# A change to a kernel

A Trainium2 kernel in raw Bass. Each change is traced through the code before it is run; then its result is given, and at the end why.

## The inputs

From the reference program:

~~~python
D_MODEL = 1024
BATCH = 1
SEQ = 2048
DEPTH = 1
MEM_LEN = 256
SB_HEADS = 4
SB_HEAD_DIM = 128
SB_WIDTH = SB_HEADS * SB_HEAD_DIM
Q_BLOCK = 128
POOL_WINDOWS = (2, 4, 8, 16)
POOL_GROUPS = 4
POOL_GROUP_DIM = 128
POOL_WIDTH = POOL_GROUPS * POOL_GROUP_DIM
LRU_BLOCKS = 8
LRU_BLOCK_DIM = 64
LRU_WIDTH = LRU_BLOCKS * LRU_BLOCK_DIM
CONV_WIDTH = 4
LRU_C = 8.0
XA_HEADS = 4
XA_HEAD_DIM = 128
XA_WIDTH = XA_HEADS * XA_HEAD_DIM
N_BRANCH = 4
BRANCH_WIDTH = 512
DN_ALPHA = (2 * DEPTH) ** 0.25
DN_BETA = (8 * DEPTH) ** -0.25
LN_EPS = 1e-5
SPLIT_SIZES = (SB_WIDTH, SB_WIDTH, SB_WIDTH, SB_WIDTH, POOL_WIDTH, POOL_WIDTH, LRU_WIDTH, LRU_WIDTH, XA_WIDTH, XA_WIDTH, N_BRANCH * D_MODEL)
IN_WIDTH = 10 * 512 + N_BRANCH * D_MODEL
kernel_name = 'hybrid_stickbreak_pool_rglru_memxattn'
_drawn_inputs = setup_inputs
def setup_inputs(seed: int = 0) -> dict:
    key = jax.random.key(seed)
    ks = jax.random.split(key, 20)
    f32 = jnp.float32
    nrm = lambda k, shape, fan_in, mult=1.0: jax.random.normal(k, shape, f32) * (fan_in ** -0.5) * mult
    x = jax.random.normal(ks[0], (BATCH, SEQ, D_MODEL), f32)
    mem = jax.random.normal(ks[1], (BATCH, MEM_LEN, D_MODEL), f32)
    w_in = nrm(ks[2], (DEPTH, D_MODEL, IN_WIDTH), D_MODEL)
    w_pool = nrm(ks[3], (DEPTH, POOL_GROUPS, POOL_GROUP_DIM, POOL_GROUP_DIM), POOL_GROUP_DIM)
    pool_scale = 1.0 + 0.02 * jax.random.normal(ks[4], (DEPTH, POOL_WIDTH), f32)
    conv_w = nrm(ks[5], (DEPTH, CONV_WIDTH, LRU_WIDTH), CONV_WIDTH)
    conv_b = 0.01 * jax.random.normal(ks[6], (DEPTH, LRU_WIDTH), f32)
    w_rg = nrm(ks[7], (DEPTH, LRU_BLOCKS, LRU_BLOCK_DIM, LRU_BLOCK_DIM), LRU_BLOCK_DIM)
    b_rg = 0.01 * jax.random.normal(ks[8], (DEPTH, LRU_WIDTH), f32)
    w_ig = nrm(ks[9], (DEPTH, LRU_BLOCKS, LRU_BLOCK_DIM, LRU_BLOCK_DIM), LRU_BLOCK_DIM)
    b_ig = 0.01 * jax.random.normal(ks[10], (DEPTH, LRU_WIDTH), f32)
    a_c = jax.random.uniform(ks[11], (DEPTH, LRU_WIDTH), f32, minval=0.9, maxval=0.999)
    sig = a_c ** (1.0 / LRU_C)
    lru_L = jnp.log(sig) - jnp.log1p(-sig)
    w_mem_kv = nrm(ks[12], (DEPTH, D_MODEL, 2 * XA_WIDTH), D_MODEL)
    w_branch = nrm(ks[13], (DEPTH, N_BRANCH, BRANCH_WIDTH, D_MODEL), BRANCH_WIDTH, DN_BETA)
    w_out = nrm(ks[14], (DEPTH, D_MODEL, D_MODEL), D_MODEL, DN_BETA)
    ln_g = 1.0 + 0.02 * jax.random.normal(ks[15], (DEPTH, D_MODEL), f32)
    ln_b = 0.02 * jax.random.normal(ks[16], (DEPTH, D_MODEL), f32)
    return {'x': x, 'mem': mem, 'w_in': w_in, 'w_pool': w_pool, 'pool_scale': pool_scale,
            'conv_w': conv_w, 'conv_b': conv_b, 'w_rg': w_rg, 'b_rg': b_rg, 'w_ig': w_ig, 'b_ig': b_ig,
            'lru_L': lru_L, 'w_mem_kv': w_mem_kv, 'w_branch': w_branch, 'w_out': w_out,
            'ln_g': ln_g, 'ln_b': ln_b}
def setup_inputs(seed=0):
    import zlib
    import numpy as np
    out = dict(_drawn_inputs(seed))
    spreads = {}
    factors = {'mem': 6.048,
     'pool_scale': 200.0,
     'conv_b': 200.0,
     'b_rg': 200.0,
     'b_ig': 200.0,
     'w_mem_kv': 5.701,
     'ln_g': 23.431,
     'ln_b': 23.421,
     'conv_w': 25.984,
     'w_rg': 64.0,
     'w_ig': 37.592,
     'lru_L': 44.536}
    for name, (base, spread) in spreads.items():
        noise = np.random.default_rng([zlib.crc32(name.encode()), seed]).standard_normal(out[name].shape)
        drawn = base * np.exp(spread * noise) if base else spread * noise
        out[name] = __import__('jax').numpy.asarray(drawn.astype(out[name].dtype))
    for name, factor in factors.items():
        out[name] = (out[name] * factor).astype(out[name].dtype)
    return out
~~~

## The kernel

This version passes the check below. Parts that the changes do not touch are left out, as marked.

~~~python
from contextlib import ExitStack
import concourse.bass as bass
from concourse import mybir
F32 = mybir.dt.float32
F32R = mybir.dt.float32r
ALU = mybir.AluOpType
ACT = mybir.ActivationFunctionType
AX_X = mybir.AxisListType.X
P = 128
SEQ = 2048
D = 1024
MEM = 256
HALVES = 2
T = SEQ // HALVES
C = 512
# ... lines 16 to 47 left out
PLAIN = {B11: (0, 0), B11 + 1: (2, 0), B21: (4, 0), B21 + 1: (6, 0), B22: (4, 1), B22 + 1: (6, 1)}
PLACE = (0, 1, 2, 3, 8, 9, 4, 5, 6, 7, 10, 11, 12, 13)
SUM_ORDER = ((T1, T1 + 1, T3, T3 + 1, T2, T2 + 1, T4, T4 + 1), (T3, T3 + 1, T1, T1 + 1, T2, T2 + 1, T4, T4 + 1))
# ... lines 51 to 57 stand in the diff
LEAD = 4
def wait_if(engine, semaphore, count):
    if count > 0:
        engine.wait_ge(semaphore, count)
def steps_of(half):
    out = []
    for c in range(NC):
        own = half * NC + c
        for k in range(own, -1, -1):
            for j in range(BLOCKS):
                out.append((c, k, j, C - P * (j + 1) if k == own else 0, k == own, k == 0))
    return out
STEPS = [steps_of(h) for h in range(HALVES)]
NS = [len(s) for s in STEPS]
ENDS = [[max(i for i, step in enumerate(s) if step[0] == c) for c in range(NC)] for s in STEPS]
ND = NC * BLOCKS
def first_step(half, h):
    return half * HEADS * NS[0] + h * NS[half]
def first_group(half, h):
    return first_step(half, h) // BLOCKS
def diagonals(half, h, s):
    return (half * HEADS + h) * ND + sum(step[4] for step in STEPS[half][:s + 1])
def filling(half, h):
    g0 = half * PAIRS
# ... lines 82 to 90 stand in the diff
    part = sum(share_of(half, t) for t in range(min(s + 1, NS[half] + TAIL)))
    made = 2 * LEAD + (n - 2 * LEAD) * part // whole
# ... lines 93 to 95 left out
def stage_of(g):
    l = g % PAIRS
    for name, first, n in (("head", 0, 0), ("merge", M0, 0), ("pool", POOL0, 1), ("merge", M1, 1), ("lru", LRU0, 2),
                           ("merge", M2, 2), ("xa", XA0, 3), ("merge", M3, 3)):
        if l >= first:
            found = name, n, l - first
    return found
def build(nc, xt, xrow, memt, w8, w4, wgate, wpool, prm, cst, ln_g, ln_b, out):
    with ExitStack() as ctx:
        base = (nc.sbuf_base + 31) // 32 * 32
        KIB = 1024
        def at(name, kib, shape, dt=F32):
            return nc.alloc_sbuf_tensor_at(name, [P] + shape, dt, offset=base + int(kib * KIB))
        def sem(name):
            return ctx.enter_context(nc.semaphore(name))
        XBH = [at(f"XBH{b}", 8 * PLACE[b], [2, C], F32R) for b in range(NU)]
        XBL = [at(f"XBL{b}", 8 * PLACE[b] + 4, [2, C], F32R) for b in range(NU)]
# ... lines 113 to 117 left out
        R = 148
        RC = R + 71.25
        Y = [at(f"Y{h}", R + k, [T]) for h, k in enumerate((20, 24, 12, 16))]
        YL = [at(f"YL{h}", R + k, [T], F32R) for h, k in enumerate((20, 24, 12, 16))]
        B = R + 48.03125
# ... lines 123 to 132 stand in the diff
        LHALO = at("LHALO", RC + 2.46875, [KB, 4])
        PHALO = at("PHALO", RC + 2.53125, [KB, HALO])
        SM = at("SM", RC + 2.78125, [32])
        SM2 = at("SM2", RC + 2.90625, [64])
        STATS = at("STATS", RC + 3.15625, [TB, 12])
        ST = [at(f"ST{i}", R + 4 * i, [T]) for i in range(3)]
        STL = [at(f"STL{i}", R + 4 * i, [T], F32R) for i in range(3)]
        KHT = [at(f"KHT{i}", R + 12 + 4 * i, [T], F32R) for i in range(2)]
# ... lines 141 to 153 stand in the diff
        PS = [at(f"PS{i}", R + 32 + 4.0625 * i, [HALO + T]) for i in range(2)]
        PLH = at("PLH", R + 40.125, [T], F32R)
        PLL = at("PLL", R + 44.125, [T], F32R)
# ... lines 157 to 159 left out
        WPH = at("WPH", R + 2, [HEADS, P], F32R)
        WPL = at("WPL", R + 28, [HEADS, P], F32R)
# ... lines 162 to 164 left out
        XC = [at(f"XC{i}", R + 32 + 4 * i, [T]) for i in range(2)]
# ... lines 166 to 168 left out
        WGR = at("WGR", R + 68.25, [2, P])
        XQH = at("XQH", R + 32, [T], F32R)
        PR = [at(f"PR{c}", R + 36 + 4 * c, [C // P, MEM]) for c in range(NC)]
        PTH = [at(f"PTH{c}", R + k, [MEM // P, C], F32R) for c, k in enumerate((44, 60.25))]
        PTL = [at(f"PTL{c}", R + k, [MEM // P, C], F32R) for c, k in enumerate((0, 64.25))]
        XQL = at("XQL", R + 48, [T], F32R)
        XQR = at("XQR", R + 48, [T])
        AG = [at(f"AG{i}", R + 52 + 4 * i, [T]) for i in range(2)]
        KM = [at(f"KM{i}", R + 68.25 + i, [MEM], F32R) for i in range(2)]
        VM = [at(f"VM{i}", R + k, [MEM // P, P], F32R) for i, k in enumerate((70.25, 28))]
        WO = [[at(f"WO{i}H", 32 * i, [KD, C], F32R), at(f"WO{i}L", 32 * i + 16, [KD, C], F32R)] for i in range(2)]
        MERGED = at("MERGED", 64, [FT, T])
        MH = [at(f"MH{i}", 96 + 4 * i, [KD, P], F32R) for i in range(2)]
        ML = [at(f"ML{i}", 104 + 4 * i, [KD, P], F32R) for i in range(2)]
# ... lines 183 to 189 left out
        MW = at("MW", 32, [MEM_TILES, KD, P])
        MRAW = at("MRAW", R + 8, [KD, MEM])
# ... lines 192 to 195 left out
        pk_v = nc.dram_tensor("pk_v", (HEADS, P, SEQ // P, 2, P), F32).ap()
# ... lines 197 to 203 left out
        Z0, Z1, JX, ACC, OB = bank("Z0"), bank("Z1"), bank("JX"), bank("ACC"), bank("OB")
        ZB, TB_ = [Z0, Z1], [JX, ACC]
        BR = [[Z0, Z1], [ACC, OB]]
        KBANK = [ACC, OB, JX, J[2]]
        ROWS = J + [JX, Z0, Z1, ACC, OB]
        w_raw, w_hi, s_raw = [sem(f"w_raw{i}") for i in range(2)], sem("w_hi"), sem("s_raw")
        a_lo, s_lo, t_lo = sem("a_lo"), sem("s_lo"), sem("t_lo")
        pr_done, cp_done, ad_done = sem("pr_done"), sem("cp_done"), sem("ad_done")
        x_in, t_raw, x_hi, x_lo = [sem(f"x_in{i}") for i in range(KD // 2)], sem("t_raw"), sem("x_hi"), sem("x_lo")
        big_raw = [sem(f"big_raw{k}") for k in range(FT)]
        c_in, c_made, exp_l, small = sem("c_in"), sem("c_made"), sem("exp_l"), sem("small")
        m_in = [sem(f"m_in{i}") for i in range(2)]
        mk_hi, mk_kept = sem("mk_hi"), sem("mk_kept")
# ... lines 217 to 227 stand in the diff
        branch_done, gate_sig, mu_done, merged = sem("branch_done"), sem("gate_sig"), sem("mu_done"), sem("merged")
        m_kept, mb_in, m_back = [sem(f"m_kept{i}") for i in range(2)], [sem(f"mb_in{i}") for i in range(2)], sem("m_back")
        pw_in, pw_hi, pw_lo = sem("pw_in"), sem("pw_hi"), sem("pw_lo")
        pl_f, pl_hi, pl_lo, mix_done = sem("pl_f"), sem("pl_hi"), sem("pl_lo"), sem("mix_done")
        gw_in, xc_act, xc_f = sem("gw_in"), sem("xc_act"), sem("xc_f")
        gates_done, l_sig, l_act = sem("gates_done"), sem("l_sig"), sem("l_act")
        l_var, l_root = sem("l_var"), sem("l_root")
        km_back, vm_back, xq_hi, xq_lo = sem("km_back"), sem("vm_back"), sem("xq_hi"), sem("xq_lo")
        sc_done, pt_hi, mx_done, ex_done = sem("sc_done"), sem("pt_hi"), sem("mx_done"), sem("ex_done")
        nm_done, tr_done, pt_done, xo_done = sem("nm_done"), sem("tr_done"), sem("pt_done"), sem("xo_done")
        wo_hi = sem("wo_hi")
        wo_dve, wo_pool = sem("wo_dve"), sem("wo_pool")
        mt_hi, mt_lod, mt_lop = sem("mt_hi"), sem("mt_lod"), sem("mt_lop")
        row_done, row_free, stat_done = sem("row_done"), sem("row_free"), sem("stat_done")
        xr_in, ln_in, var_done, std_done = [sem(f"xr_in{i}") for i in range(3)], sem("ln_in"), sem("var_done"), sem("std_done")
        inv_done, scaled, o_ready, o_rest = sem("inv_done"), sem("scaled"), sem("o_ready"), sem("o_rest")
        o_out = [sem(f"o_out{i}") for i in range(3)]
# ... lines 245 to 247 left out
        S_END = [first_step(half, HEADS) for half in range(HALVES)]
        G_END = [first_group(half, HEADS) for half in range(HALVES)]
        def y_count(half, n, h=KB):
            return half * NB * KB * NC + (n * KB + h) * NC
        def f_count(half, n, f=FT):
            return (half * NB + n) * FT + f
        def add_count(half, n, f=FT):
# ... lines 255 to 285 left out
        def _(sp):
# ... lines 287 to 312 left out
            def keep_values(g):
                half, h = g // PAIRS, g % PAIRS // 2
                hh = half * HEADS + h
                for part, of in enumerate((STL[(hh + 2) % 3], STL[(hh + 1) % 3])):
                    sp.wait_ge(v_blk, 2 * hh + 2)
                    sp.dma_start(pk_v[h, :, half * TB:(half + 1) * TB, part, :],
                                 of[:].bitcast(F32).rearrange("p (b m) -> p b m", m=P)).then_inc(v_kept, 16)
            def load_k(half, h, i):
                n, k = first_group(half, h) + i, STEPS[half][BLOCKS * i][1]
                if i == 0:
# ... lines 323 to 335 stand in the diff
                if i == 1 and l + 1 < PAIRS and g != PAIRS:
                    load_w(g + 1, 1)
# ... lines 338 to 350 left out
            def attention(half, h):
                ns, fill = NS[half], filling(half, h)
                for g, i in fill[:filled(half, h, -1)]:
                    piece(g, i)
                for s in range(ns + TAIL + 1):
                    if BLOCKS <= s and s % BLOCKS == 0 and s + BLOCKS < ns:
                        load_k(half, h, s // BLOCKS + 1)
                    if s in (ns, ns + 1) and h + 1 < HEADS:
                        load_k(half, h + 1, s - ns)
# ... lines 360 to 369 stand in the diff
            def load_merged(half, n, f):
                if f < 2:
# ... lines 372 to 550 left out
        def _(pe):
            def pass3(to, w, x, first):
                (wh, wl), (xh, xl) = w, x
                nc.tensor.matmul(to, wh, xh, start=first, stop=True, skip_group_check=True)
                nc.tensor.matmul(to, wh, xl, start=False, stop=True, skip_group_check=True)
                return nc.tensor.matmul(to, wl, xh, start=False, stop=True, skip_group_check=True)
            def block_product(to, w, w0, b, first, ks):
                for k in ks:
                    mm = pass3(to[:], (w[0][:, w0 + k, :], w[1][:, w0 + k, :]), (XBH[b][:, k, :], XBL[b][:, k, :]),
                               first and k == 0)
                return mm
            ONE, SUMMED, TWO = (WH1, WL1), (WHS, WLS), (WH2, WL2)
            def piece(g, i, ks=(0, 1)):
# ... lines 564 to 596 left out
                mm = block_product(to, w, w0 + i % 2 * 2, i, i in (0, 2, 4, 12), ks)
                if ks[-1] == 0:
                    return
                if i % 2:
                    mm.then_inc(pr_done, 1)
                if l < 2 * HEADS and l % 2 and i in (10, 12):
                    turn(g, 0 if i == 10 else 1)
            def turn(g, part):
# ... lines 605 to 610 left out
                for j in range(4):
                    mm = nc.tensor.transpose(c[:, j * P:(j + 1) * P], v[:, (4 * part + j) * P:(4 * part + j + 1) * P],
                                             IDENT[:])
                mm.then_inc(v_tr, 1)
# ... lines 615 to 619 left out
            for h in range(HEADS):
                pe.wait_ge(big_raw[h], 16)
                for k in range(KD):
                    if h == 0 and k % (KD // 2) == 0:
                        pe.wait_ge(m_in[2 * k // KD], 16)
                    mm = nc.tensor.matmul(KBANK[h][:, 0:MEM], MW[:, h, k, :], MRAW[:, k, :], start=k == 0,
                                          stop=k == KD - 1)
                mm.then_inc(mk_done, 1)
            def memory_all_values():
                for k in range(HEADS, MEM_TILES):
                    pe.wait_ge(big_raw[k], 16)
                for m in range(MEM // P):
                    to = BR[0][m][:].rearrange("p (h d) -> p h d", h=HEADS)
                    for k in range(KD):
                        mm = nc.tensor.matmul(to, MRAW[:, k, m * P:(m + 1) * P], MW[:, HEADS:, k, :], start=k == 0,
                                              stop=k == KD - 1)
                    mm.then_inc(mv_done, 1)
                pe.wait_ge(c_made, CONSTANTS)
            def scores(half, h, s):
                gs = first_step(half, h) + s
                c, k, j, a, diag, end = STEPS[half][s]
                n = gs // BLOCKS
# ... lines 642 to 645 left out
                    wait_if(pe, row_free, 2 * TB * half)
                if j == 0:
# ... lines 648 to 679 stand in the diff
                    piece(g, i)
                for s in range(ns + TAIL + 1):
# ... lines 682 to 688 stand in the diff
                        turned(half, h, s - TURN)
            def branch(half, n, i):
                for p in range(2):
# ... lines 692 to 694 left out
                    for k in range(KB):
                        if f == 0:
                            pe.wait_ge(y_lo, (half * NB + n) * KB + k + 1)
                        for m, (w, y) in enumerate(((BH, YH), (BH, YL), (BL, YH))):
                            for c in range(NC):
                                mm = nc.tensor.matmul(BR[p][c][:], w[p][:, k, :], y[k][:, c * C:(c + 1) * C],
                                                      start=(k == 0 and m == 0), stop=(k == KB - 1 and m == 2))
                    mm.then_inc(branch_done, 1)
# ... lines 703 to 710 left out
            def mixing(half, h):
# ... lines 712 to 715 left out
                for c in range(NC):
                    s = slice(c * C, (c + 1) * C)
                    mm = pass3([Z0, Z1][c][:], (WPH[:, h, :], WPL[:, h, :]), (PLH[:, s], PLL[:, s]), True)
                mm.then_inc(mix_done, 1)
            def gates(half, h):
# ... lines 721 to 726 left out
                for r in range(2):
                    for c in range(NC):
                        s = slice(c * C, (c + 1) * C)
                        mm = nc.tensor.matmul(BR[r][c][:], WGR[:, r, :], XC[h % 2][:, s], start=True, stop=True)
                    mm.then_inc(gates_done, 1)
            def memory_scores(half, h):
# ... lines 733 to 738 left out
                for c in range(NC):
                    if c:
                        wait_if(pe, y_f, y_count(half, 3, h))
                    for t in range(C // P):
                        q = slice(c * C + t * P, c * C + (t + 1) * P)
                        to = BR[c][t // 2][:, (t % 2) * MEM:(t % 2 + 1) * MEM]
                        mm = pass3(to, (XQH[:, q], XQL[:, q]), (KM[0][:], KM[1][:]), True)
                        if t % 2:
                            mm.then_inc(sc_done, 1)
            def memory_turned(half, h):
                hh = half * HEADS + h
                for c in range(NC):
                    pe.wait_ge(nm_done, 4 * (NC * hh + c + 1))
                    for m in range(MEM // P):
                        for t in range(C // P):
                            mm = nc.tensor.transpose(BR[c][m][:, t * P:(t + 1) * P], PR[c][:, t, m * P:(m + 1) * P],
                                                     IDENT[:])
                        mm.then_inc(tr_done, 1)
            def memory_values(half, h):
# ... lines 758 to 760 left out
                for c in range(NC):
                    for m in range(MEM // P):
                        mm = pass3(BR[1][c][:], (VM[0][:, m, :], VM[1][:, m, :]), (PTH[c][:, m, :], PTL[c][:, m, :]), m == 0)
                    mm.then_inc(xo_done, 1)
            for half in range(HALVES):
# ... lines 766 to 782 left out
                def part_of(t, part, ks):
                    to = ROWS[(2 * t + part) % 8]
                    for k in ks:
                        mm = pass3(to[:], (MH[t % 2][:, k, :], ML[t % 2][:, k, :]), (WO[part][0][:, k, :],
# ... lines 787 to 818 left out
        def _(act):
# ... lines 820 to 823 left out
            def first_tile(g):
# ... lines 825 to 828 left out
                nc.scalar.copy(WH1[:], RAW[0][:]).then_inc(w_hi, 1)
            def sums_of(g, second):
                act.wait_ge(s_raw, 4 * g + (4 if second else 2))
                wait_if(act, pr_done, PRODUCTS * (g - 1) + (6 if second else 4))
                k = slice(8, 16) if second else slice(0, 8)
                nc.scalar.copy(WHS[:, k, :], SR[:, k, :]).then_inc(w_hi, 1)
            def second_tile(g):
                act.wait_ge(w_raw[1], 16 * (g + 1))
                wait_if(act, pr_done, PRODUCTS * g)
                nc.scalar.copy(WH2[:], RAW[1][:, 4:8, :]).then_inc(w_hi, 1)
# ... lines 839 to 843 left out
            def room(g, p):
# ... lines 845 to 858 left out
                elif kind == "merge" and n == 0:
                    if i == 0:
                        act.wait_ge(q_kept, 16 * HEADS * (half + 1))
                        act.wait_ge(k_kept, 32 * HEADS * (half + 1))
# ... lines 863 to 869 stand in the diff
                        act.wait_ge(xo_done, NC * HEADS * (half + 1))
                    if n == 1 and i:
# ... lines 872 to 895 left out
            def shared(g, p, c, bank, made):
                act.wait_ge(pr_done, PRODUCTS * g + made)
                nc.scalar.copy(dest(g)[p][:, c * C:(c + 1) * C], J[(g + bank) % 2][:]).then_inc(cp_done, 1)
# ... lines 899 to 940 left out
            def silu_of(half, n, h, g, raw):
                wait_if(act, branch_done, f_count(half, n - 1) if n else half * NB * FT)
                act.wait_ge(ad_done, 4 * g + 4)
                nc.scalar.activation(Y[h if n else 2 + h % 2][:], raw, ACT.Tanh, scale=0.5).then_inc(sig, 1)
            def unit_hi(half, u):
# ... lines 946 to 965 left out
                nc.scalar.copy(hi, raw).then_inc(x_hi, 1)
            def keys_of(h):
                act.wait_ge(mk_done, h + 1)
                nc.scalar.copy(KMA[0][:, h, :], KBANK[h][:, 0:MEM]).then_inc(mk_hi, 1)
# ... lines 970 to 980 left out
            for dst, col, n in ((IDENT, C_ID, P), (NEVER, C_NEVER, P)):
                nc.scalar.copy(dst[:], CRAW[:, col:col + n]).then_inc(c_made, 1)
            nc.scalar.copy(COUNT[:].rearrange("p a b -> p (a b)"), CRAW[:, C_CNT:C_ALL]).then_inc(c_made, 1)
            unit_hi(0, 4)
            unit_hi(0, 5)
            def shares(half, h, s):
                gs = first_step(half, h) + s
                c, k, j, a, diag, end = STEPS[half][s]
# ... lines 989 to 1011 stand in the diff
                wait_if(act, z_done, first_step(half, h))
                if h == 0:
# ... lines 1014 to 1017 left out
            def split_queries(half, h):
# ... lines 1019 to 1021 left out
                nc.scalar.mul(QH[:], QR[:], SCALE).then_inc(q_hi, 1)
            def attention(half, h):
                ns, fill = NS[half], filling(half, h)
                split_queries(half, h)
                if h == 0:
                    table(SET_SIGMOID)
                act.wait_ge(k_kept, 32 * (half * HEADS + h + 1))
                silu_of(half, 0, h, half * PAIRS + 2 * h + 1, ST[(half * HEADS + h) % 3][:])
# ... lines 1030 to 1039 stand in the diff
                        for g, i in fill[filled(half, h, s - 2):filled(half, h, s - 1)]:
                            piece(g, i)
            def split_b(half, n, f):
                act.wait_ge(b_raw[f % 2], 16 * (f_count(half, n, f) // 2 + 1))
                wait_if(act, branch_done, f_count(half, n, f) - 1)
                if f < 2 and n == 0:
                    act.wait_ge(z_done, S_END[half])
# ... lines 1047 to 1050 left out
                nc.scalar.copy(BH[f % 2][:], BRAW[f % 2][:]).then_inc(b_hi, 1)
            def gate(g, p):
                act.wait_ge(ad_done, 4 * g + 2 + 2 * p)
                d = dest(g)[p]
                nc.scalar.activation(d, d, ACT.Tanh, scale=0.5).then_inc(gate_sig, 1)
            def split_y(half, n, heads=range(KB)):
# ... lines 1057 to 1063 left out
                for h in heads:
                    nc.scalar.copy(YH[h][:], Y[h][:]).then_inc(y_hi, 1)
            def split_out(half, k):
                act.wait_ge(big_raw[k], 16 * (half + 2))
                act.wait_ge(pr_done, PRODUCTS * PAIRS * (half + 1))
                nc.scalar.copy(WO[k // 4][0][:, :, (k % 4) * P:(k % 4 + 1) * P], OR[k][:]).then_inc(wo_hi, 1)
# ... lines 1070 to 1272 left out
        def _(dve):
# ... lines 1274 to 1384 left out
            def first_sums(second):
                a11, a12, a21, a22 = RAW[0][:, 0:4], RAW[0][:, 4:8], RAW[1][:, 0:4], RAW[1][:, 4:8]
                if not second:
# ... lines 1388 to 1390 left out
                    V_.tensor_tensor(SR[:, 4:8], SR[:, 0:4], a11, ALU.subtract).then_inc(s_raw, 1)
                    dve.wait_ge(s_raw, 2)
                    V_.tensor_tensor(SR[:, 8:12], a12, SR[:, 4:8], ALU.subtract).then_inc(s_raw, 1)
                else:
                    V_.tensor_tensor(SR[:, 12:16], a11, a21, ALU.subtract).then_inc(s_raw, 1)
# ... lines 1396 to 1415 left out
            link(V_.tensor_scalar(SM[:, KB:2 * KB], L, -1.0, None, ALU.mult))
            link(V_.tensor_tensor(SM[:, 0:KB], SM[:, KB:2 * KB], L, ALU.max))
            def decay_rates():
# ... lines 1419 to 1423 left out
                link(V_.tensor_tensor(t, e, r, ALU.mult))
                link(V_.tensor_tensor(u, t, t, ALU.mult))
                link(V_.memset(acc, 1.0 / 19.0))
                for k in range(17, 0, -2):
                    link(V_.tensor_tensor(acc, acc, u, ALU.mult))
                    link(V_.tensor_scalar(acc, acc, 1.0 / k, None, ALU.add))
                link(V_.tensor_tensor(acc, acc, t, ALU.mult))
                link(V_.tensor_scalar(acc, acc, -2.0 * LRU_C, None, ALU.mult))
                link(V_.tensor_scalar(e, L, 0.0, LRU_C, ALU.min, ALU.mult))
                link(V_.tensor_tensor(PRM[:, :, P_NSP], acc, e, ALU.add))
                link(V_.tensor_scalar(PRM[:, :, P_NSPH], PRM[:, :, P_NSP], 0.5, None, ALU.mult))
                link(V_.tensor_scalar(PRM[:, :, P_BR:P_BI + 1], PRM[:, :, P_BR:P_BI + 1], 0.5, None, ALU.mult))
                link(V_.memset(HSTATE[:], 0.0))
            def masked(half, h, s):
# ... lines 1438 to 1459 stand in the diff
                y = Y[2 + h % 2][:, c * C:(c + 1) * C]
                V_.tensor_tensor(y, OB[:], y, ALU.mult).then_inc(y_f, 1)
            def rest_queries(half, h):
                dve.wait_ge(q_hi, half * HEADS + h + 1)
                V_.scalar_tensor_tensor(QL[:], QR[:], SCALE, QH[:].bitcast(F32), ALU.mult, ALU.subtract
                                        ).then_inc(q_lo, 1)
# ... lines 1466 to 1471 stand in the diff
                for g, i in fill[:filled(half, h, -1)]:
                    piece(g, i)
                for s in range(ns + TAIL + 1):
                    if 1 <= s <= ns:
                        remainder(half, h, s - 1)
                    if s < ns and STEPS[half][s][4]:
                        masked(half, h, s)
                    if 0 <= s - TURN - 1 < ns:
                        turned_lo(half, h, s - TURN - 1)
                    if s == ENDS[half][0] + TAIL + 1:
# ... lines 1482 to 1485 left out
            def gated(half, n, f):
# ... lines 1487 to 1490 left out
                for c in range(NC):
                    s = slice(c * C, (c + 1) * C)
                    to = GT[f % 4][:, s] if n else MB[f % 2][:, s]
                    mm = V_.scalar_tensor_tensor(to, GT[f % 4][:, s], 1.0, BR[f % 2][c][:], ALU.add, ALU.mult)
                mm.then_inc(mu_done, 1)
# ... lines 1496 to 1503 left out
            def rest_y(half, n, heads=range(KB)):
                for h in heads:
                    dve.wait_ge(y_hi, (half * NB + n) * KB + h + 1)
                    V_.tensor_tensor(YL[h][:], Y[h][:], YH[h][:].bitcast(F32), ALU.subtract).then_inc(y_lo, 1)
# ... lines 1508 to 1575 left out
            def convolve(half, h):
                xc, LU = XC[h % 2], LU_[h % 2]
                dve.wait_ge(xc_act, 3 * (half * HEADS + h) + 3)
                for j in range(1, TAPS):
                    mm = V_.scalar_tensor_tensor(xc[:], LU[:, 1 + j:1 + j + T], PRM[:, h, j:j + 1], xc[:], ALU.mult,
# ... lines 1581 to 1652 left out
            def residual(half, t, part):
# ... lines 1654 to 1656 left out
                V_.scalar_tensor_tensor(RES[t % 3][:, s], RES[t % 3][:, s], ROWS_UP * ALPHA, ROWS[(2 * t + part) % 8][:],
                                        ALU.mult, ALU.add).then_inc(row_free, 1)
# ... lines 1659 to 1669 left out
            def normed(half, t):
# ... lines 1671 to 1675 left out
                V_.scalar_tensor_tensor(RES[t % 3][:, 0:n], RES[t % 3][:, 0:n], ln[:, L_INV:L_INV + 1], LNB[:, 0:n],
                                        ALU.mult, ALU.add).then_inc(o_ready, 1)
            for half in range(HALVES):
# ... lines 1679 to 1692 left out
                else:
# ... lines 1694 to 1696 left out
                    def memory_values_rest():
                        for m in range(MEM // P):
                            dve.wait_ge(mk_hi, HEADS + m + 1)
                            V_.tensor_tensor(VMA[1][:, :, m, :], BR[0][m][:].rearrange("p (h d) -> p h d", h=HEADS),
                                             VMA[0][:, :, m, :].bitcast(F32), ALU.subtract).then_inc(mv_free, 1)
                    pair(g0, {1: lambda: [unit_lo(0, u) for u in (8, 9)],
                              5: lambda: [unit_lo(0, u) for u in (10, 11, 12, 13)], 9: memory_values_rest})
# ... lines 1704 to 1711 stand in the diff
                if half == 0:
                    decay_rates()
# ... lines 1714 to 1766 left out
        def _(pool):
            G_ = nc.gpsimd
            def rest_of_first(g):
                pool.wait_ge(w_hi, 4 * g + 1)
                pool.wait_ge(a_lo, g)
                G_.tensor_tensor(WL1[:], RAW[0][:], WH1[:].bitcast(F32), ALU.subtract).then_inc(a_lo, 1)
            def sum_raw(g, j):
# ... lines 1774 to 1779 left out
                G_.tensor_tensor(SR[:, 4 * j:4 * j + 4], a, b, op).then_inc(s_raw, 1)
            def rest_of_sums(g, second, parts=(0, 1)):
# ... lines 1782 to 1784 left out
                for part in parts:
                    k = slice(8 * second + 4 * part, 8 * second + 4 * part + 4)
                    low = G_.tensor_tensor(WLS[:, k, :], SR[:, k, :], WHS[:, k, :].bitcast(F32), ALU.subtract)
# ... lines 1788 to 1817 left out
                    if i in after:
                        after[i]()
# ... lines 1820 to 1830 stand in the diff
                    piece(g, i)
                for s in range(ns + TAIL + 1):
                    if 1 <= s <= ns:
# ... lines 1834 to 1837 left out
            def rest_b(half, n, f):
                pool.wait_ge(b_hi, f_count(half, n, f) + 1)
                if n == 0 and f < 2:
                    pool.wait_ge(pv_done, 2 * G_END[half])
                G_.tensor_tensor(BL[f % 2][:], BRAW[f % 2][:], BH[f % 2][:].bitcast(F32), ALU.subtract).then_inc(b_lo, 1)
            def add(half, f):
# ... lines 1844 to 1846 left out
                G_.tensor_tensor(MERGED[:, f, :], MB[f % 2][:], GT[f % 4][:], ALU.add).then_inc(merged, 1)
# ... lines 1848 to 1870 left out
            def pooled(half, h):
                pool.wait_ge(pl_hi, half * HEADS + h + 1)
                G_.tensor_tensor(PLL[:], PS[POOL_OUT[h]][:, HALO:], PLH[:].bitcast(F32), ALU.subtract).then_inc(pl_lo, 1)
            def pool_weights(half):
                pool.wait_ge(pw_hi, half + 1)
                G_.tensor_tensor(WPL[:], WPR[:], WPH[:].bitcast(F32), ALU.subtract).then_inc(pw_lo, 1)
            def rest_out(half, k):
# ... lines 1878 to 1880 left out
                G_.tensor_tensor(lo, OR[k][:], hi.bitcast(F32), ALU.subtract).then_inc(wo_pool, 1)
# ... lines 1882 to 1967 left out
~~~

## The check

Each version is built for the chip and then run in the instruction-level simulator with its race detector on. The run must end, and the outputs must be finite and agree with the reference within bounds. A version can fail by a data race, a semaphore race, a deadlock, NaN or inf, wrong values, a read of memory that it has not written, or a refusal by the build. The simulator fills memory that was never written with NaN and refuses most reads of bytes that still belong to an earlier tile.

## Change 1, to the kernel above

~~~diff
--- before.py
+++ after.py
@@ -51,7 +51,7 @@
 HI_ORDER = ((0, 1, 2, 3, 4, 5, 10, 11, 6, 7, 8, 9, 12, 13), (4, 5, 0, 1, 10, 11, 2, 3, 6, 7, 8, 9, 12, 13))
 LO_ORDER = ((0, 1, 2, 3, 4, 5, 6, 7, 8, 9, 10, 11, 12, 13), (4, 5, 0, 1, 2, 3, 6, 7, 8, 9, 10, 11, 12, 13))
 BLOCKS = C // P
-NW, NV = 3, 3
+HALF = C // 2
 KEPT = 4
 LAST = 768
 TURN, TAIL = 2, 4
@@ -82,9 +82,9 @@
     pairs = [g0 + 2 * h + 2, g0 + 2 * h + 3] if h + 1 < HEADS else [g0 + M0]
     return [(g, i) for g in pairs for i in range(PIECES)]
 def with_values(s):
-    return s >= TAIL and (s - TAIL) % BLOCKS == BLOCKS - 1
+    return s >= TAIL and (s - TAIL) % 2 == 1
 def share_of(half, s):
-    return 0 if with_values(s) else 2 if half and (s < TURN or s >= NS[half]) else 1
+    return 1 if with_values(s) else 4 if half else 2
 def halves_filled(half, h, s):
     n = 2 * PIECES * (2 if h + 1 < HEADS else 1)
     whole = sum(share_of(half, t) for t in range(NS[half] + TAIL))
@@ -123,10 +123,8 @@
         BRAW = [at(f"BRAW{i}", B + 2 * i, [KB, P]) for i in range(2)]
         BH = [at(f"BH{i}", B + 4 + 2 * i, [KB, P], F32R) for i in range(2)]
         BL = [at(f"BL{i}", B + 8 + 2 * i, [KB, P], F32R) for i in range(2)]
-        IDENT = at("IDENT", RC, [P])
-        NEVER = at("NEVER", RC + 0.5, [P])
-        LEFT = at("LEFT", RC + 1, [2, BLOCKS])
-        ONE = at("ONE", RC + 1.0625, [1])
+        IDENT = at("IDENT", RC + 1, [P])
+        NEVER = at("NEVER", RC + 1.5, [P])
         COUNT = at("COUNT", RC + 2, [len(WINDOWS), HALO])
         PRM = at("PRM", RC + 2.25, [KB, P_ALL])
         HSTATE = at("HSTATE", RC + 2.40625, [KB])
@@ -141,13 +139,13 @@
         QH = at("QH", R + 20, [T], F32R)
         QL = at("QL", R + 24, [T], F32R)
         QR = at("QR", R + 24, [T])
-        REST = at("REST", R + 28, [NW, C + 2])
-        GR = [REST[:, i, 0:C + 1] for i in range(NW)]
-        W = [at(f"W{i}", R + 34.03125 + 2 * i, [C]) for i in range(NW)]
-        WTH = at("WTH", R + 40.03125, [BLOCKS, C], F32R)
+        SHARE = [at(f"SHARE{i}", R + 28 + 2 * i, [C]) for i in range(2)]
+        REST = at("REST", R + 32, [BLOCKS, C + 2])
+        WTH = at("WTH", R + 40.03125, [2, BLOCKS, HALF], F32R)
         KC = [at(f"KC{i}", R + 48.03125 + 4 * i, [2, C], F32R) for i in range(2)]
-        WTL = at("WTL", R + 56.03125, [BLOCKS, C], F32R)
-        VC = [at(f"VC{i}", R + 64.03125 + 2 * i, [2, 2, P], F32R) for i in range(NV)]
+        KEEP = at("KEEP", R + 56.03125, [2, C + 2])
+        WTL = at("WTL", R + 60.0625, [2, BLOCKS, HALF], F32R)
+        VC = at("VC", R + 68.0625, [BLOCKS, 2, P], F32R)
         GT = [ST[1], ST[2], ST[0], at("GT3", R + 28, [T])]
         YH = [at(f"YH{h}", R + k, [T], F32R) for h, k in enumerate((40, 32, 36, 44))]
         MB = [at(f"MB{i}", R + 60.25 + 4 * i, [T]) for i in range(2)]
@@ -217,11 +215,11 @@
         mk_done, mk_free, mv_done, mv_free = sem("mk_done"), sem("mk_free"), sem("mv_done"), sem("mv_free")
         q_kept, k_kept, v_kept, y_kept = sem("q_kept"), sem("k_kept"), sem("v_kept"), sem("y_kept")
         k_hi, k_lo, q_in, q_hi, q_lo = sem("k_hi"), sem("k_lo"), sem("q_in"), sem("q_hi"), sem("q_lo")
-        k_in, v_in = [sem(f"k_in{i}") for i in range(2)], [sem(f"v_in{i}") for i in range(NV)]
+        k_in, v_in = [sem(f"k_in{i}") for i in range(2)], sem("v_in")
         y_back = sem("y_back")
         v_tr, v_hi, v_blk = sem("v_tr"), sem("v_hi"), sem("v_blk")
         z_done, z_masked, rest_done, share_done = sem("z_done"), sem("z_masked"), sem("rest_done"), sem("share_done")
-        scan_done, w_done, left_done, one_made = sem("scan_done"), sem("w_done"), sem("left_done"), sem("one_made")
+        scan_done, w_done, ones_made = sem("scan_done"), sem("w_done"), sem("ones_made")
         wt_done, wt_hi, wt_lo, pv_done = sem("wt_done"), sem("wt_hi"), sem("wt_lo"), sem("pv_done")
         sig, sil, y_f, y_hi, y_lo = sem("sig"), sem("sil"), sem("y_f"), sem("y_hi"), sem("y_lo")
         b_raw, b_hi, b_lo = [sem(f"b_raw{i}") for i in range(2)], sem("b_hi"), sem("b_lo")
@@ -323,13 +321,12 @@
                     sp.wait_ge(k_kept, 32 * (half * HEADS + h + 1))
                 wait_if(sp, z_done, BLOCKS * (n - 1))
                 sp.dma_start(KC[n % 2][:].bitcast(F32), pk_k[h, :, k ^ 1]).then_inc(k_in[n % 2], 16)
-            def load_v(half, h, i, u):
-                n, k = 2 * (first_group(half, h) + i) + u, STEPS[half][BLOCKS * i][1]
-                if i == 0 and u == 0:
+            def load_v(half, h, i):
+                n, k = first_group(half, h) + i, STEPS[half][BLOCKS * i][1]
+                if i == 0:
                     sp.wait_ge(v_kept, 32 * (half * HEADS + h + 1))
-                wait_if(sp, pv_done, n - NV + 1)
-                first = BLOCKS * (k ^ 1) + 2 - 2 * u
-                sp.dma_start(VC[n % NV][:].bitcast(F32), pk_v[h, :, first:first + 2]).then_inc(v_in[n % NV], 16)
+                wait_if(sp, pv_done, 2 * n)
+                sp.dma_start(VC[:].bitcast(F32), pk_v[h, :, BLOCKS * (k ^ 1):BLOCKS * (k ^ 1) + BLOCKS]).then_inc(v_in, 16)
             def piece(g, i):
                 half, l = g // PAIRS, g % PAIRS
                 head = l < 2 * HEADS
@@ -360,10 +357,10 @@
                     if s == 1 and h in (1, 2):
                         sp.wait_ge(y_f, y_count(half, 0, h))
                         sp.dma_start(pk_y[h - 1], Y[h + 1][:]).then_inc(y_kept, 16)
-                    if s < ns and s % BLOCKS == 1:
-                        load_v(half, h, s // BLOCKS, 0)
-                    elif 0 < s <= ns and s % BLOCKS == 0:
-                        load_v(half, h, s // BLOCKS - 1, 1)
+                    if s == 1:
+                        load_v(half, h, 0)
+                    elif BLOCKS < s <= ns and s % BLOCKS == 0:
+                        load_v(half, h, s // BLOCKS - 1)
                     if s:
                         for g, i in fill[filled(half, h, s - 2):filled(half, h, s - 1)]:
                             piece(g, i)
@@ -648,32 +645,31 @@
                     pe.wait_ge(k_in[n % 2], 16 * (n // 2 + 1))
                 wait_if(pe, share_done, gs - 1)
                 q = slice(c * C + j * P, c * C + (j + 1) * P)
-                pass3(ZB[gs % 2][:, a:C], (QH[:, q], QL[:, q]), (KC[n % 2][:, 0, a:C], KC[n % 2][:, 1, a:C]), True
+                pass3(ZB[gs % 2][:, 0:C - a], (QH[:, q], QL[:, q]), (KC[n % 2][:, 0, a:C], KC[n % 2][:, 1, a:C]), True
                       ).then_inc(z_done, 1)
             def turned(half, h, s):
                 gs = first_step(half, h) + s
                 c, k, j, a, diag, end = STEPS[half][s]
                 pe.wait_ge(w_done, gs + 1)
                 wait_if(pe, wt_lo, gs - 1)
-                for b in range(j + 1 if diag else BLOCKS):
-                    at_ = C - P * (b + 1)
-                    mm = nc.tensor.transpose(TB_[gs % 2][:, b * P:(b + 1) * P], W[gs % NW][:, at_:at_ + P], IDENT[:])
+                n = C - a
+                for b in range(n // P):
+                    w = REST[:, j, n - P * (b + 1):n - P * b]
+                    mm = nc.tensor.transpose(TB_[gs % 2][:, b * P:(b + 1) * P], w, IDENT[:])
                 mm.then_inc(wt_done, 1)
             def values(half, h, i):
-                n = first_group(half, h) + i
-                c, k, j, a, diag, end = STEPS[half][BLOCKS * i]
-                if diag:
+                n, gp = first_group(half, h) + i // 2, 2 * first_group(half, h) + i
+                c, k, j, a, diag, end = STEPS[half][2 * i]
+                if diag and j == 0:
                     wait_if(pe, y_f, y_count(half, 0, h) + c)
-                pe.wait_ge(wt_lo, BLOCKS * (n + 1))
-                for b in range(BLOCKS):
-                    u, q = 2 * n + b // 2, P * b if diag else 0
-                    if b % 2 == 0:
-                        pe.wait_ge(v_in[u % NV], 16 * (u // NV + 1))
-                    v = VC[u % NV]
-                    mm = pass3(OB[:, q:C], (v[:, 1 - b % 2, 0, :], v[:, 1 - b % 2, 1, :]),
-                               (WTH[:, b, q:C], WTL[:, b, q:C]), diag and b == 0)
-                    if b % 2:
-                        mm.then_inc(pv_done, 1)
+                pe.wait_ge(wt_lo, 2 * (gp + 1))
+                pe.wait_ge(v_in, 16 * (n + 1))
+                blocks = j + 2 if diag else BLOCKS
+                for b in range(blocks):
+                    q = P if diag and b == j + 1 else 0
+                    mm = pass3(OB[:, j * P + q:j * P + HALF], (VC[:, BLOCKS - 1 - b, 0, :], VC[:, BLOCKS - 1 - b, 1, :]),
+                               (WTH[:, gp % 2, b, q:HALF], WTL[:, gp % 2, b, q:HALF]), diag and b == 0)
+                mm.then_inc(pv_done, 1)
             def attention(half, h):
                 ns, fill = NS[half], filling(half, h)
                 for g, i in fill[:filled(half, h, -1)]:
@@ -682,7 +678,7 @@
                     if s < ns:
                         scores(half, h, s)
                     if with_values(s) and s < ns + TAIL:
-                        values(half, h, (s - TAIL) // BLOCKS)
+                        values(half, h, (s - TAIL) // 2)
                     for k in range(halves_filled(half, h, s - 1), halves_filled(half, h, s)):
                         piece(*fill[k // 2], (k % 2,))
                     if 0 <= s - TURN < ns:
@@ -863,7 +859,7 @@
                         act.wait_ge(v_kept, 32 * HEADS * (half + 1))
                         act.wait_ge(sil, half * NB * KB + HEADS)
                     elif p:
-                        act.wait_ge(left_done, S_END[half])
+                        act.wait_ge(w_done, S_END[half])
                 elif kind == "merge":
                     gates_read(half, n - 1, 2 * i + p + 4)
                     if n == 3 and i:
@@ -989,23 +985,19 @@
                 act.wait_ge(z_done, gs + 1)
                 if diag:
                     act.wait_ge(z_masked, diagonals(half, h, s))
-                wait_if(act, left_done, gs - NW + 1)
-                if diag:
-                    act.wait_ge(one_made, 1)
-                else:
-                    act.wait_ge(left_done, gs - BLOCKS + 1)
-                nc.scalar.copy(GR[gs % NW][:, a:a + 1], ONE[:] if diag else LEFT[:, (gs // BLOCKS - 1) % 2, j:j + 1])
-                nc.scalar.activation(GR[gs % NW][:, a + 1:C + 1], ZB[gs % 2][:, a:C], ACT.Sigmoid, scale=-1.0
+                n = C - a
+                wait_if(act, scan_done, gs - 1)
+                nc.scalar.activation(KEEP[:, gs % 2, 1:n + 1], ZB[gs % 2][:, 0:n], ACT.Sigmoid, scale=-1.0
                                      ).then_inc(rest_done, 1)
-                wait_if(act, wt_done, gs - NW + 1)
-                nc.scalar.activation(W[gs % NW][:, a:C], ZB[gs % 2][:, a:C], ACT.Sigmoid).then_inc(share_done, 1)
+                wait_if(act, w_done, gs - 1)
+                nc.scalar.activation(SHARE[gs % 2][:, 0:n], ZB[gs % 2][:, 0:n], ACT.Sigmoid).then_inc(share_done, 1)
             def turned_hi(half, h, s):
                 gs = first_step(half, h) + s
                 c, k, j, a, diag, end = STEPS[half][s]
                 n = j + 1 if diag else BLOCKS
                 act.wait_ge(wt_done, gs + 1)
-                wait_if(act, pv_done, 2 * (gs // BLOCKS))
-                nc.scalar.copy(WTH[:, 0:n, j * P:(j + 1) * P], TB_[gs % 2][:, 0:n * P].rearrange("p (b q) -> p b q", q=P)
+                wait_if(act, pv_done, gs // 2 - 1)
+                nc.scalar.copy(WTH[:, gs // 2 % 2, 0:n, j % 2 * P:(j % 2 + 1) * P], TB_[gs % 2][:, 0:n * P].rearrange("p (b q) -> p b q", q=P)
                                ).then_inc(wt_hi, 1)
             def load_queries(half, h):
                 act.wait_ge(q_kept, 16 * (half * HEADS + h + 1))
@@ -1030,10 +1022,10 @@
                 for g, i in fill[:filled(half, h, -1)]:
                     piece(g, i)
                 for s in range(ns + TAIL + 1):
+                    if 0 <= s - TURN - 1 < ns:
+                        turned_hi(half, h, s - TURN - 1)
                     if s < ns:
                         shares(half, h, s)
-                    if 0 <= s - TURN - 1 < ns:
-                        turned_hi(half, h, s - TURN - 1)
                     if s == ns and h + 1 < HEADS:
                         load_queries(half, h + 1)
                     if s:
@@ -1438,22 +1430,27 @@
                 gs = first_step(half, h) + s
                 a = STEPS[half][s][3]
                 dve.wait_ge(z_done, gs + 1)
-                z = ZB[gs % 2][:, a:a + P]
+                z = ZB[gs % 2][:, 0:P]
                 V_.tensor_tensor(z, z, NEVER[:], ALU.add).then_inc(z_masked, 1)
             def remainder(half, h, s):
                 gs = first_step(half, h) + s
                 c, k, j, a, diag, end = STEPS[half][s]
                 dve.wait_ge(rest_done, gs + 1)
-                g = GR[gs % NW][:, a + 1:C + 1]
-                V_.tensor_tensor_scan(g, g, g, GR[gs % NW][:, a:a + 1], ALU.mult, ALU.min).then_inc(scan_done, 1)
+                n, before = C - a, C - STEPS[half][s - BLOCKS][3]
+                if h == 0 and s < 2:
+                    dve.wait_ge(ones_made, half + 1)
+                wait_if(dve, wt_done, gs - BLOCKS + 1)
+                g = KEEP[:, gs % 2, 0:n + 1]
+                V_.tensor_tensor_scan(REST[:, j, 0:n + 1], g, g, 1.0 if diag else REST[:, j, before:before + 1], ALU.mult,
+                                      ALU.min).then_inc(scan_done, 1)
             def turned_lo(half, h, s):
                 gs = first_step(half, h) + s
                 c, k, j, a, diag, end = STEPS[half][s]
-                n, q = j + 1 if diag else BLOCKS, slice(j * P, (j + 1) * P)
+                n, p, q = j + 1 if diag else BLOCKS, gs // 2 % 2, slice(j % 2 * P, (j % 2 + 1) * P)
                 dve.wait_ge(wt_hi, gs + 1)
-                wait_if(dve, pv_done, 2 * (gs // BLOCKS))
-                V_.tensor_tensor(WTL[:, 0:n, q], TB_[gs % 2][:, 0:n * P].rearrange("p (b q) -> p b q", q=P),
-                                 WTH[:, 0:n, q].bitcast(F32), ALU.subtract).then_inc(wt_lo, 1)
+                wait_if(dve, pv_done, gs // 2 - 1)
+                V_.tensor_tensor(WTL[:, p, 0:n, q], TB_[gs % 2][:, 0:n * P].rearrange("p (b q) -> p b q", q=P),
+                                 WTH[:, p, 0:n, q].bitcast(F32), ALU.subtract).then_inc(wt_lo, 1)
             def output(half, h, c):
                 dve.wait_ge(pv_done, 2 * (first_group(half, h) + (ENDS[half][c] + 1) // BLOCKS))
                 dve.wait_ge(sil, half * NB * KB + h + 1)
@@ -1466,6 +1463,8 @@
             def attention(half, h):
                 ns, fill = NS[half], filling(half, h)
                 rest_queries(half, h)
+                if h == 0:
+                    V_.memset(KEEP[:, :, 0:1], 1.0).then_inc(ones_made, 1)
                 if h:
                     output(half, h - 1, 1)
                 silu(half, 0, h, ST[(half * HEADS + h) % 3][:])
@@ -1704,8 +1703,6 @@
                     pair(g0 + 1)
                 dve.wait_ge(mk_kept, 64)
                 dve.wait_ge(c_made, CONSTANTS)
-                if half == 0:
-                    V_.memset(ONE[:], 1.0).then_inc(one_made, 1)
                 for h in range(HEADS):
                     attention(half, h)
                 output(half, HEADS - 1, 1)
@@ -1820,11 +1817,11 @@
             def weights(half, h, s):
                 gs = first_step(half, h) + s
                 c, k, j, a, diag, end = STEPS[half][s]
-                n, r, w = gs // BLOCKS, GR[gs % NW], W[gs % NW]
+                n = C - a
                 pool.wait_ge(share_done, gs + 1)
                 pool.wait_ge(scan_done, gs + 1)
-                G_.tensor_tensor(w[:, a:C], w[:, a:C], r[:, a:C], ALU.mult).then_inc(w_done, 1)
-                G_.tensor_copy(LEFT[:, n % 2, j:j + 1], r[:, C:C + 1]).then_inc(left_done, 1)
+                w = REST[:, j, 0:n]
+                G_.tensor_tensor(w, w, SHARE[gs % 2][:, 0:n], ALU.mult).then_inc(w_done, 1)
             def attention(half, h):
                 ns, fill = NS[half], filling(half, h)
                 for g, i in fill[:filled(half, h, -1)]:
~~~

### Trace

1. Hunks in order.
- Constants: NW and NV go, HALF=256 comes.
- `with_values`/`share_of`: values on every second step, fill weights 1, 2 or 4.
- Layout: IDENT and NEVER move, LEFT and ONE go. GR and W give way to SHARE, KEEP and a REST of four rows. WTH and WTL gain a pair index, and VC becomes one tile.
- Semaphores: `v_in` is single, `left_done` and `one_made` go, `ones_made` comes.
- SP: `load_v` fetches four blocks.
- PE: `scores` writes ZB from column 0, `turned` reads REST, `values` handles half of OB per call.
- ACT: `room` waits on w_done, `shares` loses its copy, `turned_hi` uses pairs and runs first.
- DVE: `masked`, `remainder`, `turned_lo` and a memset of KEEP change.
- Pool: `weights` works in place.

2. Space.
- SHARE is R+28..32. REST is 4*514*4 = 8224 B, R+32..40.03125, ending where WTH starts. WTH ends at 48.03125.
- KEEP is 4112 B, 56.03125..60.046875, below WTL at 60.0625. WTL ends at 68.0625.
- VC is 4096 B, 68.0625..72.0625, i.e. up to RC+0.8125. IDENT is now RC+1..1.5, NEVER RC+1.5..2, COUNT at RC+2.
- These attention tiles do not overlap each other, and the top of the layout does not grow.

3. Does the scan still give the same product? KEEP[0]=1, so the first output is min(initial*1, 1) = initial. Element i is the running product and element n the carry. Pool multiplies only 0:n, so the carry survives. For the first non-diagonal group `before` is C-a of four steps earlier: 128, 256, 384, 512 for j=0..3, exactly the carry positions. The initial lies within the output range, but it is a scalar taken at the start. Values agree with the old LEFT scheme.

4. Is that carry ordered? Step gs waits `wt_done` at gs-3, so the transpose of step gs-4 is done. That transpose waited `w_done` gs-3, and Pool waited `scan_done` gs-3. The same-engine read after write is therefore behind a semaphore, and so is the reuse of the row.

5. KEEP and SHARE slots: ACT waits `scan_done` gs-1 before KEEP[gs%2], so scan gs-2 is finished, and `w_done` gs-1 before SHARE. The memset of column 0 is seen through `ones_made` half+1 at s<2, one step for each slot. ACT writes only 1:n+1. In half 1 the bytes had held BL. DVE had already waited for the branch products, since `gated` reads their banks. Users in the left-out lines (setup, output rows) cannot be checked.

6. GT3 lies over SHARE: `act.wait_ge(w_done, S_END[half])` covers its readers. YH over REST: the last `turned_hi` on ACT has waited for the last `wt_done`. BL over KEEP: `rest_b` waits for all of `pv_done`, which follows every scan.

7. V loads.
- For fg = first group, s=1 loads group fg after `pv_done` 2*fg. s=8 loads fg+1 after 2*(fg+1), met by `values` i=1 at PE s=7. s=ns loads the last group.
- `values` i=2 runs at s=9 and wants v_in 16*(fg+2).
- PE at s=7 issues `values` before its pieces, so SP at s=8 waits for nothing behind its own later loads.
- Only one load is ever in flight: the next needs products that had waited for the full count. The single v_in is sound.
- Block index BLOCKS-1-b gives 3, 2, 1, 0, as before.

8. Pair slots.
- `turned_hi` for step t waits `pv_done` t//2-1, i.e. pair t//2-2 finished. That pair runs at PE iteration 2*(t//2-2)+5, at most t+1, while step t is turned at t+2. No cycle.
- ACT doing `turned_hi(s-3)` before `shares(s)` needs PE iteration s-1 only.
- PE s=5 takes pair 0 and needs wt_lo for steps 0 and 1, from DVE iterations 3 and 4.
- The last call is at s=ns+3, i=ns/2-1. Total pv_done is 2 per group, which fits `output` and `rest_b`.

9. OB between chunks: with E=ENDS[0], the last values of c=0 run at s=E+4, `output(...,0)` at E+5, and the first values of c=1 at E+6 after the y_f wait at `diag and j == 0`. Ordered.

10. Columns inside `values`. A diagonal pair j=0 has blocks 0 and 1, block 1 only at columns 128:256. Pair j=2 has blocks 0..3, block 3 at 384:512 only. Unwritten parts of WTH are not read. Masking at 0:P and transposes at n-P*(b+1) match the shift of a.

11. What does `start` do now? The old line started once per chunk, over all of OB (b=0, q=0). The new line is `diag and b == 0`, true in two calls.
- Pair j=0 starts on OB[:, 0:256], and b=1 adds to it.
- Pair j=2 starts on OB[:, 256:512].
The Trainium skill's PSUM page states that a first_mm matmul clears the written bits of the whole 2 KiB bank over the quadrants it writes, data untouched. OB is one bank, and all 128 partitions are written. After pair j=2, columns 0:256 keep their diagonal sums but their bits are clear.

12. Does anything then add to columns 0:256? Half 0, c=0 has own=0 and only the diagonal group, so `output` reads intact data. Half 0, c=1 has own=1: groups k=1 (diag), then k=0 with diag False. Its pair j=0 issues OB[:, 0:256] with start False and b=0. The bits are clear, so the first product overwrites the diagonal's sum. Later products add to the overwritten value. Columns 256:512 keep their bits and accumulate correctly. Half 1 with own=2 and 3 loses the same part once per chunk.

13. Could something make this harmless? The y_f wait was narrowed to j==0 but the start flag was not. `skip_group_check=True` silences the group check, and the PSUM page says no error is raised. The lost term is the nearest 512 keys, where stick-breaking places most of the weight. Queries 512..767 and the first half of both later chunks are wrong in all four heads, finite, and reach the output through w_branch. The doubt left is whether the simulator clears a full bank or only the addressed columns. In the printed passing code, `memory_scores` starts twice in a bank but never adds afterwards to the earlier half, so it does not decide this.

14. Weighing: the semaphore traces and space close on printed lines, and the scan rewrite is sound. The one fault is the second start in OB, hit on every schedule from half 0, c=1. It should show as finite wrong values. Should the clear be narrower in the simulator, the version would pass.

Verdict before the run: it gives wrong values (chance of passing: 27 in 100).

### Result

The version passed the check.

## Why change 1 passed

A near version read memory that it had not written, or went out of bounds:

~~~text
RuntimeError: Attempt to read data for sbuf tensor KEEP_135 (id: 92) accessed memory that's potentially conflicting with
  - XRAW3_214 (line 108, 
~~~

From that version to this one:

~~~diff
--- before.py
+++ after.py
@@ -1438,6 +1438,6 @@
                 dve.wait_ge(rest_done, gs + 1)
                 n, before = C - a, C - STEPS[half][s - BLOCKS][3]
-                if first_step(half, h) == 0 and s < 2:
-                    dve.wait_ge(ones_made, 1)
+                if h == 0 and s < 2:
+                    dve.wait_ge(ones_made, half + 1)
                 wait_if(dve, wt_done, gs - BLOCKS + 1)
                 g = KEEP[:, gs % 2, 0:n + 1]
@@ -1464,4 +1464,6 @@
                 ns, fill = NS[half], filling(half, h)
                 rest_queries(half, h)
+                if h == 0:
+                    V_.memset(KEEP[:, :, 0:1], 1.0).then_inc(ones_made, 1)
                 if h:
                     output(half, h - 1, 1)
@@ -1702,6 +1704,4 @@
                 dve.wait_ge(mk_kept, 64)
                 dve.wait_ge(c_made, CONSTANTS)
-                if half == 0:
-                    V_.memset(KEEP[:, :, 0:1], 1.0).then_inc(ones_made, 1)
                 for h in range(HEADS):
                     attention(half, h)
~~~

The initialised column was the easiest thing to break. Each scan begins on column 0 of KEEP, which only a memset fills: ACT writes `KEEP[:, gs % 2, 1:n + 1]`. Those bytes are shared. `BL[0]` and `BL[1]` start at R+56.03125 and R+58.03125, so they cover both column-0 cells (the second is 2056 B into KEEP). They are written in half 0's merges, after the first memset.

The near version made that memset only `if half == 0`, and only the first two scans of half 0's first head waited for it. Its run ended on a read of `KEEP` that conflicted with `XRAW3`, another tile over those bytes. Likely it was the second half's first scan; the message names no instruction. This version puts `V_.memset(KEEP[:, :, 0:1], 1.0).then_inc(ones_made, 1)` in `attention` under `h == 0`, so it runs in each half, and the first two scans wait for `half + 1`. No printed merge runs between heads.

The rule, from the message and the section on the check, is that most reads of bytes that still belong to another tile are refused, so such bytes must be rewritten before a read like this scan's.

The second start in OB also passed. The PSUM page says it clears the written bits of the whole bank. Why the simulator's result stayed in bounds is not shown, and on a chip it is not run.

The trace in hindsight. Steps 11 to 13 carried the wrong forecast. They took `diag and b == 0`, true for pairs j=0 and j=2 of one OB bank, and assumed that the checker would clear the whole bank and that the loss would exceed the bounds. Neither was established. Step 13 raised the first doubt, then never sized the loss against the check. By the PSUM page the hazard remains for a chip, so the reading of the page stands while the forecast for the checker does not.

Step 13 also says the lost term is "the nearest 512 keys". The j=0 pair multiplies `j + 2` = 2 blocks, so at most 256 keys are lost.

Step 5 met the deciding place and noted that the bytes had held BL and that the wait is half+1. It treated this as slot ordering and did not say that without the per-half memset the second half would read foreign bytes. Step 14 then named only the second start in OB as a risk, and not this access. The offsets of BL and KEEP and the `h == 0` memset show it before any run.

To carry over. When a constant cell is set once in a tile whose bytes other phases reuse, check that it is rewritten after each reuse and that the first reader's count rises with it. Where two starts share one PSUM bank, keep the page's forecast for the chip apart from the forecast for the checker.
